# A change to a kernel

A Trainium2 kernel in Tile for eight cores. Each change is traced through the code before it is run; then its result is given, and at the end why.

## The inputs

From the reference program:

~~~python
D_MODEL = 1024
BATCH = 1
SEQ = 1024
DEPTH = 1
N_META = 16
D_CONV = D_MODEL
CONV_WIDTH = 31
HG_HEADS = 8
HG_DK = 128
HG_DV = D_MODEL // HG_HEADS
D_HK = HG_HEADS * HG_DK
D_HV = HG_HEADS * HG_DV
CHUNK = 64
EPS = 1e-6
SPLIT_SIZES = (D_CONV, D_CONV, D_CONV, D_HK, D_HK, D_HV, D_HV, D_MODEL, D_MODEL)
D_IN = D_CONV * 3 + D_HK * 2 + D_HV * 2 + D_MODEL * 2
kernel_name = "hybrid_conformer_hgrn2_gated_block"
_first_inputs = setup_float32
_narrow_inputs = setup_float32
_drawn_inputs = setup_float32
def setup_float32(seed: int = 0) -> dict:
    key = jax.random.key(0)
    ks = jax.random.split(key, 16)
    f32 = jnp.float32
    nrm = lambda k, shape, s: jax.random.normal(k, shape, f32) * s
    return {
        "x": nrm(ks[0], (BATCH, SEQ, D_MODEL), 1.0),
        "meta_tokens": nrm(ks[1], (N_META, D_MODEL), 1.0),
        "norm_g": 1.0 + nrm(ks[2], (DEPTH, D_MODEL), 0.02),
        "w_in": nrm(ks[3], (DEPTH, D_MODEL, D_IN), D_MODEL ** -0.5),
        "conv_w": nrm(ks[4], (DEPTH, CONV_WIDTH, D_CONV), CONV_WIDTH ** -0.5),
        "conv_b": nrm(ks[5], (DEPTH, D_CONV), 0.02),
        "ln_g": 1.0 + nrm(ks[6], (DEPTH, D_CONV), 0.02),
        "ln_b": nrm(ks[7], (DEPTH, D_CONV), 0.02),
        "w_conv_out": nrm(ks[8], (DEPTH, D_CONV, D_MODEL), D_CONV ** -0.5),
        "lb_logits": nrm(ks[9], (DEPTH + 1, D_HK), 0.5),
        "gnorm_g": 1.0 + nrm(ks[10], (DEPTH, D_HV), 0.02),
        "w_rec_out": nrm(ks[11], (DEPTH, D_HV, D_MODEL), D_HV ** -0.5),
        "w_out": nrm(ks[12], (DEPTH, D_MODEL, D_MODEL), D_MODEL ** -0.5),
        "final_g": 1.0 + nrm(ks[13], (D_MODEL,), 0.02),
    }
def setup_float32(seed=0):
    import zlib
    import numpy as np
    out = dict(_first_inputs(seed))
    spreads = {}
    factors = {'norm_g': 5.198,
     'conv_b': 7.996,
     'ln_g': 8.0,
     'ln_b': 8.0,
     'lb_logits': 3.279,
     'gnorm_g': 8.0,
     'final_g': 2.742}
    for name, (base, spread) in spreads.items():
        noise = np.random.default_rng([zlib.crc32(name.encode()), seed]).standard_normal(out[name].shape)
        drawn = base * np.exp(spread * noise) if base else spread * noise
        out[name] = __import__('jax').numpy.asarray(drawn.astype(out[name].dtype))
    for name, factor in factors.items():
        out[name] = (out[name] * factor).astype(out[name].dtype)
    return out
def setup_float32(seed=0):
    out = dict(_narrow_inputs(seed))
    wider = {'ln_g': 5.31, 'ln_b': 5.58, 'gnorm_g': 4.03, 'final_g': 3.09}
    for name, times in wider.items():
        mean = out[name].mean()
        out[name] = (mean + times * (out[name] - mean)).astype(out[name].dtype)
    return out
def setup_float32(seed=0):
    import zlib
    import numpy as np
    out = dict(_drawn_inputs(seed))
    spreads = {}
    factors = {}
    for name, (base, spread) in spreads.items():
        noise = np.random.default_rng([zlib.crc32(name.encode()), seed]).standard_normal(out[name].shape)
        drawn = base * np.exp(spread * noise) if base else spread * noise
        out[name] = __import__('jax').numpy.asarray(drawn.astype(out[name].dtype))
    for name, factor in factors.items():
        out[name] = (out[name] * factor).astype(out[name].dtype)
    return out
def setup_inputs():
    return {k: jnp.asarray(v).astype(jnp.bfloat16) for k, v in setup_float32(0).items()}
~~~

## The kernel

This version passes the check below.

~~~python
import numpy as np
import ml_dtypes
import concourse.tile as tile
import concourse.bass as bass
from concourse import mybir
ACT = mybir.ActivationFunctionType
ALU = mybir.AluOpType
BF = mybir.dt.bfloat16
F32 = mybir.dt.float32
I16 = mybir.dt.int16
CORES = ("core_a", "core_b", "hbm")
EPS = 1e-6
P = 128
NP = 2
TP = 512
NCH = 4
MT = 16
S_A, S_B, S_Z, S_Q, S_F, S_I, S_G, S_MC, S_MR = range(9)
def input_shard_spec():
    return {
        "conv_w": (None, None, CORES),
        "conv_b": (None, CORES),
        "gnorm_g": (None, CORES),
        "lb_logits": (None, CORES),
    }
def _consts():
    ident = np.eye(128)
    m32 = np.tile(np.eye(32), (4, 1))
    masks = []
    s = np.arange(128)[:, None] % 32
    t = np.arange(32)[None, :]
    for B in (1, 2, 4, 8, 16):
        masks.append(((t // B) % 2 == 1) & (s // B == t // B - 1))
    esel = np.zeros((128, 32))
    for k in range(31):
        esel[k, 30 - k] = 1
    fold = (np.arange(128)[:, None] % 64 == np.arange(128)[None, :] % 64)
    tab = np.concatenate([ident, m32] + masks + [esel, fold / 1024, 2 * ident], axis=1).astype(np.float32)
    return tab
def kernel(tc, ins, outs):
    nc = tc.nc
    pid = nc.sync.partition_id()
    tab = _consts()
    ctab = nc.inline_tensor(tab.astype(ml_dtypes.bfloat16), name="ctab")
    groups = [list(range(8))]
    sync_dep = mybir.DependencyInfo(mybir.DependencyClass.Sync, mybir.DependencyReason.DATA)
    ET = mybir.EngineType
    with (
        tc.sbuf_pool(name="sb", bufs=1) as sb,
        tc.psum_pool(name="pj", bufs=4) as pj,
        tc.psum_pool(name="hg", bufs=2) as hg,
        tc.psum_pool(name="tl", bufs=2) as tl,
        tc.sbuf_pool(name="wk", bufs=2) as wk,
        tc.sbuf_pool(name="w1", bufs=1) as w1,
        tc.sbuf_pool(name="xs", bufs=9) as xs,
    ):
        def T(shape, dt, name):
            return sb.tile(shape, dt, name=name)
        def PS(pool, shape, dt, name):
            return pool.tile(shape, dt, name=name, tag=pool_tag[id(pool)])
        pool_tag = {id(pj): "pj", id(hg): "hg", id(tl): "tl"}
        rc = {}
        XP = (0, 1, 2, 4, 6, 8)
        XK = [(i, k - a) for i, (a, b) in enumerate(zip(XP, XP[1:])) for k in range(a, b)]
        for k in range(5):
            rc["x", k] = T([P, 2 * (XP[k + 1] - XP[k]), 8, 64], BF, f"X{k}")
        for p in range(NP):
            for nm in ("c", "sz", "tc", "tr", "o"):
                rc[nm, p] = T([P, 8, 64], BF, f"r_{nm}{p}")
            rc["out", p] = T([P, 8, 512], BF, f"r_out{p}")
        def pace(dma, after):
            tc.add_manual_dep(dma.ins, after.ins.name, sync_dep, reason="keep the DMA queues short")
        with (
            tc.collective(replica_groups=groups, shared_outs=[t[:] for t in rc.values()], sems=len(rc)) as cc,
            tc.manual_schedule(engines={ET.PE, ET.Activation, ET.DVE, ET.Pool, ET.SP}),
        ):
            sem = {k: s for k, s in zip(rc, cc.sems)}
            todo = []
            def a2a(key, src):
                def send():
                    inc = cc.remote_dma_broadcast_einops(
                        rc[key][:], src.rearrange("p (s f) -> p s f", s=8), remote_sem=sem[key], rearrange="R P S F -> S P R F")
                    cc.wait_inc(sem[key], inc, acquire=[rc[key][:]])
                todo.append(send)
            def flush():
                while todo:
                    todo.pop(0)()
            xl = T([P, 1024], BF, "xl")
            nc.sync.dma_start(out=xl[:], in_=ins["x"][0].rearrange("(h t) n -> h t n", h=2)[:, bass.ds(pid * 64, 64), :])
            nc.scalar.preload_act_table(ACT.Silu)
            ct = T([P, tab.shape[1]], BF, "ct")
            nc.scalar.dma_start(out=ct[:], in_=ctab[:, :])
            ident = ct[:, 0:128]
            m32 = ct[:, 128:160]
            masks = {B: ct[:, 160 + 32 * i:192 + 32 * i] for i, B in enumerate((1, 2, 4, 8, 16))}
            esel = ct[:, 320:352]
            foldm = ct[:, 352:480]
            id2 = ct[:, 480:608]
            prm1 = T([16, 128], BF, "prm1")
            nc.vector.memset(prm1[:], 0.0)
            nc.scalar.dma_start(out=prm1[0:8, :], in_=ins["norm_g"][0].rearrange("(a b) -> a b", b=128))
            nc.scalar.dma_start(out=prm1[8:10, :], in_=ins["lb_logits"][:, :])
            xm = T([MT, 1024], BF, "xm")
            nc.scalar.dma_start(out=xm[:], in_=ins["meta_tokens"][:, :])
            prm = T([64, 128], BF, "prm")
            nc.vector.memset(prm[:], 0.0)
            nc.gpsimd.dma_start(out=prm[0:31, :], in_=ins["conv_w"][0])
            nc.gpsimd.dma_start(out=prm[32:40, :], in_=ins["ln_g"][0].rearrange("(a b) -> a b", b=128))
            nc.gpsimd.dma_start(out=prm[40:48, :], in_=ins["ln_b"][0].rearrange("(a b) -> a b", b=128))
            nc.gpsimd.dma_start(out=prm[48:49, :], in_=ins["conv_b"][:, :])
            nc.gpsimd.dma_start(out=prm[49:50, :], in_=ins["gnorm_g"][:, :])
            win = ins["w_in"][0].rearrange("(k p) (s n) -> p k s n", p=P, s=9)
            w = [T([P, 8, 128], BF, f"w{s}") for s in range(9)]
            def load_w(s, after=None):
                d = nc.sync.dma_start(out=w[s][:], in_=win[:, :, s, bass.ds(pid * 128, 128)])
                if after is not None:
                    pace(d, after)
            for s in (S_F, S_Q):
                load_w(s)
            wout = {}
            for nm in ("w_conv_out", "w_rec_out", "w_out"):
                wout[nm] = [T([P, 4, 1024], BF, f"{nm}{h}") for h in range(2)]
            fg = T([P, 512], BF, "fg")
            def load_late(after):
                for h in range(2):
                    pace(nc.sync.dma_start(out=fg[64 * h:64 * h + 64, :], in_=ins["final_g"][h * 512:(h + 1) * 512].unsqueeze(0).broadcast_to([64, 512])), after)
            def load_wo(i, after):
                nm, h = ("w_rec_out", "w_conv_out", "w_out")[i // 4], i % 4
                d = nc.sync.dma_start(out=wout[nm][h // 2][:, (h % 2) * 2:(h % 2) * 2 + 2, :], in_=ins[nm][0, h * 256:(h + 1) * 256, :].rearrange("(k p) n -> p k n", p=P))
                pace(d, after)
            def WO(nm, k, c0, c1):
                return wout[nm][k // 4][:, k % 4, c0:c1]
            mhalf = T([P, 8], F32, "mhalf")
            nc.vector.memset(mhalf[:], -0.5)
            ones = T([P, 128], BF, "ones")
            nc.vector.memset(ones[:], 1.0 / 1024)
            sq = T([P, 4], F32, "sq")
            rs = T([P, 2], F32, "rs")
            nc.vector.memset(sq[:], 1.0)
            junk = w1.tile([P, 512], BF, name="junk")
            junk2 = w1.tile([P, 512], BF, name="junk2")
            def stats(t, c, n):
                nc.scalar.activation(junk[0:n, :], t[:, 0:512], ACT.Square, accum_out=sq[0:n, 2 * c:2 * c + 1])
                nc.vector.scalar_tensor_tensor(junk2[0:n, :], t[:, 512:1024], 1.0, t[:, 512:1024], ALU.mult, ALU.mult, accum_out=sq[0:n, 2 * c + 1:2 * c + 2])
                nc.vector.tensor_scalar(sq[0:n, 2 * c:2 * c + 1], sq[0:n, 2 * c:2 * c + 1], sq[0:n, 2 * c + 1:2 * c + 2], 1024 * EPS, ALU.add, ALU.add)
                nc.gpsimd.tensor_tensor(rs[0:n, c:c + 1], sq[0:n, 2 * c:2 * c + 1], mhalf[0:n, 0:1], ALU.pow)
            wrm = PS(tl, [P, 512], F32, "wrm")
            def warm(n):
                for _ in range(n):
                    nc.tensor.matmul(wrm[:], lhsT=ident, rhs=ct[:, 0:512], start=True, stop=True)
            pp1 = PS(hg, [P, 16], BF, "pp1")
            nc.tensor.transpose(pp1[:], prm1[:], ct[0:16, 0:16])
            pc1 = T([P, 16], F32, "pc1")
            warm(6)
            stats(xl, 0, P)
            nc.vector.tensor_copy(pc1[:], pp1[:])
            ng = pc1[:, 0:8]
            dg = T([P, P], BF, "dg")
            nc.vector.tensor_scalar(dg[:], ident, rs[:, 0:1], 32.0, ALU.mult, ALU.mult)
            evac = []
            pxs = []
            for kq in range(4):
                px = PS(pj, [P, 2, 128], F32, "px")
                for i in range(2):
                    k = 2 * kq + i
                    nc.tensor.matmul(px[:, i, :], lhsT=xl[:, k * 128:(k + 1) * 128], rhs=dg[:], start=True, stop=True)
                pxs.append(px)
            for i in range(5):
                k0, k1 = XP[i], XP[i + 1]
                xTl = T([P, k1 - k0, 128], BF, f"xTl{i}")
                if i in (0, 2, 4):
                    ev = nc.vector.tensor_tensor(xTl[:], pxs[k0 // 2][:, k0 % 2:k0 % 2 + k1 - k0, :], ng[:, k0:k1].unsqueeze(2).broadcast_to([P, k1 - k0, 128]), ALU.mult)
                else:
                    for k in range(k0, k1):
                        ev = nc.scalar.activation(xTl[:, k - k0, :], pxs[k // 2][:, k % 2, :], ACT.Copy, scale=ng[:, k:k + 1])
                evac.append(ev)
                key = ("x", i)
                inc = cc.remote_dma_broadcast_einops(
                    rc[key][:], xTl[:].rearrange("p k (a t) -> p (k a) t", a=2), remote_sem=sem[key], repeat="R P K F -> S P K R F")
                cc.wait_inc(sem[key], inc, acquire=[rc[key][:]])
            lbd = T([P, 4], F32, "lbd")
            def bounds():
                nc.vector.tensor_tensor(lbd[:, 0:1], pc1[:, 8:9], pc1[:, 9:10], ALU.subtract)
                nc.scalar.activation(lbd[:, 0:1], lbd[:, 0:1], ACT.Tanh, scale=0.5)
                nc.vector.tensor_scalar(lbd[:, 1:2], lbd[:, 0:1], -0.25, 0.25, ALU.mult, ALU.add)
                nc.vector.tensor_scalar(lbd[:, 2:3], lbd[:, 1:2], -1.0, 1.0, ALU.mult, ALU.add)
                nc.vector.tensor_scalar(lbd[:, 3:4], lbd[:, 1:2], -1.0, None, ALU.mult)
            foldf = T([P, 128], F32, "foldf")
            pc = T([P, 64], F32, "pc")
            wv = T([P, 32], BF, "wv")
            lng, lnb = pc[:, 32:40], pc[:, 40:48]
            cb, gn = pc[:, 48:49], pc[:, 49:50]
            def params():
                nc.vector.tensor_copy(foldf[:], foldm)
                pp = PS(hg, [P, 64], BF, "pp")
                nc.tensor.transpose(pp[:], prm[:], ct[0:64, 0:64])
                nc.vector.tensor_copy(pc[:], pp[:])
                wvp = PS(tl, [P, 4, 8], F32, "wvp")
                e4 = esel[0:31, :].rearrange("k (j s) -> k s j", s=4)
                for g in range(4):
                    for s in range(4):
                        nc.tensor.matmul(wvp[32 * s:32 * s + 32, g, :], lhsT=prm[0:31, 32 * g:32 * g + 32], rhs=e4[:, s, :], start=True, stop=True)
                nc.vector.tensor_scalar(wv[:], wvp[:].rearrange("p g j -> p (g j)"), 0.5, None, ALU.mult)
            def XR(p, k):
                return rc["x", XK[k][0]][:, 2 * XK[k][1] + p, :, :].rearrange("p r t -> p (r t)")
            def mm8(ps, p, s, k0=0, k1=8):
                for k in range(k0, k1):
                    i = nc.tensor.matmul(ps[:], lhsT=w[s][:, k, :], rhs=XR(p, k), start=k == 0, stop=k == 7)
                return i
            loads = []
            def ld(after):
                if loads:
                    loads.pop(0)(after)
            def proj(p, s, mid=(), nld=(1, 1)):
                ps = PS(pj, [P, 512], F32, f"pp{s}")
                i = mm8(ps, p, s, 0, 4)
                flush()
                for fn in mid[0:1]:
                    fn()
                if nld[0]:
                    ld(i)
                i = mm8(ps, p, s, 4, 8)
                for fn in mid[1:]:
                    fn()
                if nld[1]:
                    ld(i)
                E[0]["i"] = i
                return ps
            def proj_m(ps, s):
                for k in range(8):
                    nc.tensor.matmul(ps, lhsT=w[s][:, k, :], rhs=xTm[:, k, :], start=k == 0, stop=k == 7)
            Sf = None
            E = [{}, {}]
            xTm = T([P, 8, MT], BF, "xTm")
            def meta_stats():
                stats(xm, 1, MT)
                dm = T([MT, MT], BF, "dm")
                nc.vector.tensor_scalar(dm[:], ct[0:MT, 0:MT], rs[0:MT, 1:2], 32.0, ALU.mult, ALU.mult)
                E[0].update(dm=dm)
            def meta_T():
                psm = PS(hg, [P, 8, MT], F32, "psm")
                for k in range(8):
                    nc.tensor.matmul(psm[:, k, :], lhsT=xm[:, k * 128:(k + 1) * 128], rhs=E[0]["dm"][:], start=True, stop=True)
                nc.vector.tensor_tensor(xTm[:], psm[:], ng.unsqueeze(2).broadcast_to([P, 8, MT]), ALU.mult)
            def vproj(p, mid):
                psv = PS(pj, [P, NCH, 128], F32, "psv")
                for c in range(NCH):
                    for k in range(8):
                        i = nc.tensor.matmul(psv[:, c, :], lhsT=XR(p, k)[:, c * 128:(c + 1) * 128], rhs=w[S_I][:, k, :], start=k == 0, stop=k == 7)
                    if c % 2 == 1:
                        ld(i)
                        mid[c // 2]()
                V = wk.tile([P, NCH, 128], BF, name="V")
                nc.scalar.activation(V[:], psv[:], ACT.Copy)
                E[p].update(V=V)
            def fq_phase():
                bank = {}
                for k in range(8):
                    for s in (S_F, S_Q):
                        for p in range(NP):
                            if k == 0:
                                bank[s, p] = PS(pj, [P, 512], F32, f"fq{s}{p}")
                            i = mm8(bank[s, p], p, s, k, k + 1)
                    if k == 1:
                        meta_T()
                    elif k == 2:
                        params()
                    elif k == 3:
                        meta_f()
                    if k % 2 == 1:
                        ld(i)
                for p in range(NP):
                    off = MT if p == 0 else 0
                    if p == 1:
                        E[p].update(th=wk.tile([P, TP], F32, name="th"))
                    E[p].update(off=off, L=TP + off)
                    nc.scalar.activation(E[p]["th"][:, off:], bank[S_F, p][:], ACT.Tanh, scale=0.5)
                    if p == 0:
                        fk(0)
                for p in range(NP):
                    q = wk.tile([P, TP], BF, name="q")
                    nc.scalar.activation(q[:], bank[S_Q, p][:], ACT.Silu)
                    E[p].update(q=q)
                fk(1)
            def meta_f():
                pm = PS(hg, [P, MT], F32, "pm")
                proj_m(pm[:], S_F)
                th = wk.tile([P, TP + MT], F32, name="th")
                nc.scalar.activation(th[:, 0:MT], pm[:], ACT.Tanh, scale=0.5)
                E[0].update(th=th)
            def meta_v():
                pm = PS(hg, [MT, 128], F32, "pmv")
                for k in range(8):
                    nc.tensor.matmul(pm[:], lhsT=xTm[:, k, :], rhs=w[S_I][:, k, :], start=k == 0, stop=k == 7)
                vm = T([MT, 128], BF, "vm")
                nc.scalar.activation(vm[:], pm[:], ACT.Copy)
                E[0].update(vm=vm)
            def fk(p):
                off, L, th = (E[p][n] for n in ("off", "L", "th"))
                f = T([P, L], F32, f"f{p}")
                KS = T([P, L], BF, f"KS{p}")
                nc.vector.tensor_scalar(KS[:], th[:], 1.0, lbd[:, 3:4], ALU.subtract, ALU.mult)
                nc.vector.tensor_scalar(f[:], th[:], lbd[:, 1:2], lbd[:, 2:3], ALU.mult, ALU.add)
                E[p].update(f=f, KS=KS)
            def qp(p):
                QP = T([P, TP], BF, f"QP{p}")
                nc.vector.tensor_tensor(QP[:], E[p]["q"][:], E[p]["f"][:, E[p]["off"]:], ALU.mult)
                E[p].update(QP=QP)
            def levels(p):
                nonlocal Sf
                off, f, KS, q = (E[p][n] for n in ("off", "f", "KS", "q"))
                A = wk.tile([P, NCH, 128], BF, name="A")
                nc.gpsimd.memset(A[:], 0.0)
                Ac = T([P, NCH, 32], BF, f"Ac{p}")
                def low(qq):
                    at = PS(hg, [P, NCH, 32], F32, "at")
                    for c in range(NCH):
                        for j in range(4):
                            o0 = c * 128 + 32 * j
                            nc.tensor.matmul(at[32 * j:32 * j + 32, c, :], lhsT=KS[:, off + o0:off + o0 + 32], rhs=qq[:, o0:o0 + 32], start=True, stop=True)
                    return at
                at = low(q)
                qp(p)
                QP = E[p]["QP"]
                nc.vector.tensor_tensor(Ac[:], at[:], m32.unsqueeze(1).broadcast_to([P, NCH, 32]), ALU.mult)
                yield
                D, o = f, off
                for B in (1, 2, 4, 8, 16, 32, 64):
                    n = TP // (2 * B)
                    if B <= 16:
                        at = low(QP)
                    elif B == 32:
                        e = PS(hg, [P, NCH, 32], F32, "e32")
                        for c in range(NCH):
                            for j in (0, 64):
                                o0 = c * 128 + j
                                nc.tensor.matmul(e[j:j + 32, c, :], lhsT=KS[:, off + o0:off + o0 + 32], rhs=QP[:, o0 + 32:o0 + 64], start=True, stop=True)
                        nc.scalar.activation(A[0:32, :, 32:64], e[0:32], ACT.Copy)
                        nc.scalar.activation(A[64:96, :, 96:128], e[64:96], ACT.Copy)
                    else:
                        e = PS(hg, [64, NCH, 64], F32, "e64")
                        for c in range(NCH):
                            o0 = c * 128
                            nc.tensor.matmul(e[:, c, :], lhsT=KS[:, off + o0:off + o0 + 64], rhs=QP[:, o0 + 64:o0 + 128], start=True, stop=True)
                        nc.scalar.activation(A[0:64, :, 64:128], e[:], ACT.Copy)
                    mo = o if B <= 8 else 0
                    nk = n + (mo // 2)
                    Dk = D[:, o - mo:].rearrange("p (n two) -> p n two", two=2)
                    Dx = D[:, o:].rearrange("p (n two) -> p n two", two=2)
                    k0 = off if B > 8 else 0
                    KV = KS[:, k0:].rearrange("p (n two b) -> p n two b", two=2, b=B)
                    QV = QP[:].rearrange("p (n two b) -> p n two b", two=2, b=B)
                    nc.gpsimd.tensor_tensor(KV[:, :, 0, :], KV[:, :, 0, :], Dk[:, :, 1].unsqueeze(2).broadcast_to([P, nk, B]), ALU.mult)
                    nc.vector.tensor_tensor(QV[:, :, 1, :], QV[:, :, 1, :], Dx[:, :, 0].unsqueeze(2).broadcast_to([P, n, B]), ALU.mult)
                    D2 = T([P, nk], F32, f"D{p}_{B}")
                    nc.vector.tensor_tensor(D2[:], Dk[:, :, 0], Dk[:, :, 1], ALU.mult)
                    if B <= 16:
                        nc.vector.copy_predicated(Ac[:], masks[B].bitcast(I16).unsqueeze(1).broadcast_to([P, NCH, 32]), at[:])
                    D, o = D2, mo // 2
                    yield
                    if B == 8 and p == 0:
                        kt = PS(hg, [MT, 128], BF, "ktm")
                        nc.tensor.transpose(kt[:], KS[:, 0:MT], ident)
                        ktm = T([MT, 128], BF, "ktms")
                        nc.scalar.activation(ktm[:], kt[:], ACT.Copy)
                        E[0].update(ktm=ktm)
                    if B == 16 and p == 0:
                        um = PS(hg, [P, 128], F32, "um")
                        nc.tensor.matmul(um[:], lhsT=E[0]["ktm"][:], rhs=E[0]["vm"][:], start=True, stop=True)
                        Sf = T([P, 128], F32, "S0")
                        nc.vector.tensor_copy(Sf[:], um[:])
                for j in range(4):
                    nc.gpsimd.tensor_copy(A[32 * j:32 * j + 32, :, 32 * j:32 * j + 32], Ac[32 * j:32 * j + 32])
                E[p].update(A=A, D=D)
                kt = PS(hg, [P, NCH, 128], BF, "kt")
                for c in range(NCH):
                    nc.tensor.transpose(kt[:, c, :], KS[:, off + c * 128:off + (c + 1) * 128], ident)
                KT = wk.tile([P, NCH, 128], BF, name="KT")
                nc.scalar.activation(KT[:], kt[:], ACT.Copy)
                E[p].update(KT=KT)
                yield
            def states(p):
                nonlocal Sf
                QP, V, A, D, KT = (E[p][n] for n in ("QP", "V", "A", "D", "KT"))
                U = PS(hg, [P, NCH, 128], F32, "U")
                for c in range(NCH):
                    nc.tensor.matmul(U[:, c, :], lhsT=KT[:, c, :], rhs=V[:, c, :], start=True, stop=True)
                Sbs = []
                for c in range(NCH):
                    Sb = T([P, 128], BF, f"Sb{p}{c}")
                    nc.scalar.activation(Sb[:], Sf[:], ACT.Copy)
                    Sbs.append(Sb)
                    if not (p == NP - 1 and c == NCH - 1):
                        S2 = T([P, 128], F32, f"S{p}{c}")
                        nc.vector.scalar_tensor_tensor(S2[:], Sf[:], D[:, c:c + 1], U[:, c, :], ALU.mult, ALU.add)
                        Sf = S2
                E[p].update(Sbs=Sbs)
            def outs_mm(p):
                QP, V, A, Sbs = (E[p][n] for n in ("QP", "V", "A", "Sbs"))
                O = PS(hg, [P, NCH, 128], F32, "O")
                for c in range(NCH):
                    nc.tensor.matmul(O[:, c, :], lhsT=A[:, c, :], rhs=V[:, c, :], start=True, stop=False)
                    nc.tensor.matmul(O[:, c, :], lhsT=QP[:, c * 128:(c + 1) * 128], rhs=Sbs[c][:], start=False, stop=True)
                ob = wk.tile([P, NCH, 128], BF, name="ob")
                nc.scalar.activation(ob[:], O[:], ACT.Copy)
                o2 = w1.tile([P, NCH, 128], BF, name="o2")
                nc.vector.tensor_tensor(o2[:], ob[:], ob[:], ALU.mult)
                os_ = T([P, NCH], F32, f"os{p}")
                nc.vector.reduce_sum(os_[:], o2[:], axis=mybir.AxisListType.X)
                nc.vector.tensor_scalar(os_[:], os_[:], 1.0 / 128, EPS, ALU.mult, ALU.add)
                orr = T([P, NCH], F32, f"or{p}")
                nc.gpsimd.tensor_tensor(orr[:], os_[:], mhalf[:, 0:NCH], ALU.pow)
                E[p].update(ob=ob, orr=orr)
            def odiag(p):
                ob, orr = (E[p][n] for n in ("ob", "orr"))
                ds = []
                for c in range(NCH):
                    d = wk.tile([P, 128], BF, name=f"do{c}")
                    nc.vector.tensor_scalar(d[:], ident, orr[:, c:c + 1], None, ALU.mult)
                    ds.append(d)
                E[p].update(ds=ds)
            def osend(p):
                ob, ds, sg = (E[p][n] for n in ("ob", "ds", "sg"))
                oT = PS(hg, [P, TP], F32, "oT")
                for c in range(NCH):
                    nc.tensor.matmul(oT[:, c * 128:(c + 1) * 128], lhsT=ob[:, c, :], rhs=ds[c][:], start=True, stop=True)
                og = wk.tile([P, TP], BF, name="og")
                nc.vector.scalar_tensor_tensor(og[:], oT[:], gn, sg[:], ALU.mult, ALU.mult)
                a2a(("o", p), og[:])
            H = 32
            def glu_meta():
                aw = T([P, H + TP], BF, "aw0")
                nc.gpsimd.memset(aw[:, 0:H - MT], 0.0)
                pm2 = PS(tl, [P, 4, 128], F32, "pm2")
                proj_m(pm2[:, 0, 0:MT], S_A)
                proj_m(pm2[:, 1, 0:MT], S_B)
                tbm = T([P, MT], F32, "tbm")
                nc.scalar.activation(tbm[:], pm2[:, 1, 0:MT], ACT.Tanh, scale=0.5)
                nc.vector.scalar_tensor_tensor(aw[:, H - MT:H], tbm[:], 1.0, pm2[:, 0, 0:MT], ALU.add, ALU.mult)
                E[0].update(aw=aw)
            def glu(p, mid1=(), mid2=()):
                psb = proj(p, S_B, mid1, (p == 0, 1))
                tb = wk.tile([P, TP], BF, name="tb")
                nc.scalar.activation(tb[:], psb[:], ACT.Tanh, scale=0.5)
                psa = proj(p, S_A, mid2, (p == 1, 0))
                if p == 0:
                    glu_meta()
                    aw = E[0]["aw"]
                else:
                    aw = T([P, H + TP], BF, "aw1")
                    nc.gpsimd.tensor_copy(aw[:, 0:H], E[0]["aw"][:, TP:TP + H])
                nc.vector.scalar_tensor_tensor(aw[:, H:], tb[:], 1.0, psa[:], ALU.add, ALU.mult)
                ad = nc.dram_tensor(f"ad{p}", [P, H + TP], BF)
                nc.sync.dma_start(out=ad[:, :], in_=aw[:])
                ld(E[0]["i"])
                a4 = wk.tile([P, 4, 540], BF, name="a4")
                for s in range(4):
                    nc.sync.dma_start(out=a4[32 * s:32 * s + 32], in_=ad[:, 4 - s:544 - s].rearrange("(g c) t -> c g t", g=4))
                E[p].update(a4=a4)
            def zgate(p, mid=()):
                ps = proj(p, S_Z, mid)
                sz = wk.tile([P, TP], BF, name="sz")
                nc.scalar.activation(sz[:], ps[:], ACT.Silu)
                a2a(("sz", p), sz[:])
            def ggate(p, mid=()):
                ps = proj(p, S_G, mid, (1, 0))
                sg = T([P, TP], BF, f"sg{p}")
                nc.scalar.activation(sg[:], ps[:], ACT.Silu)
                E[p].update(sg=sg)
            def conv(p, mid=()):
                a4 = E[p]["a4"]
                cp = PS(pj, [P, TP], F32, "cp")
                for j in range(8):
                    for g in range(4):
                        i = nc.tensor.matmul(cp[32 * g:32 * g + 32, :], lhsT=w4[:, g * 8 + j, :], rhs=a4[:, g, 28 - 4 * j:28 - 4 * j + TP], start=j == 0, stop=j == 7)
                    if j == 3:
                        flush()
                        if mid:
                            mid[0]()
                        ld(i)
                for fn in mid[1:]:
                    fn()
                ld(i)
                cs = wk.tile([P, TP], BF, name="cs")
                nc.scalar.activation(cs[:], cp[:], ACT.Identity, bias=cb)
                a2a(("c", p), cs[:])
            def mgate(p, nm, s, mid=()):
                ps = proj(p, s, mid)
                tg = wk.tile([P, TP], BF, name=f"tg_{nm}")
                nc.scalar.activation(tg[:], ps[:], ACT.Tanh, scale=0.5)
                a2a((nm, p), tg[:])
            def ln_mu(p):
                cR = rc["c", p]
                mu = PS(tl, [P, 64], F32, "mu")
                for r in range(8):
                    nc.tensor.matmul(mu[:], lhsT=ones[:], rhs=cR[:, r, :], start=r == 0, stop=r == 7)
                mus = T([P, 64], F32, f"mus{p}")
                nc.vector.tensor_copy(mus[:], mu[:])
                d = xs.tile([P, 8, 64], BF, name="d", tag="x")
                nc.vector.tensor_tensor(d[:], cR[:], mus[:].unsqueeze(1).broadcast_to([P, 8, 64]), ALU.subtract)
                d2 = xs.tile([P, 8, 64], BF, name="d2", tag="x")
                nc.vector.tensor_tensor(d2[:], d[:], d[:], ALU.mult)
                E[p].update(d=d, d2=d2)
            def ln_var(p):
                d2 = E[p]["d2"]
                var = PS(tl, [64, 1], F32, "var")
                for r in range(8):
                    nc.tensor.matmul(var[:], lhsT=d2[:, r, :], rhs=ones[:, 0:1], start=r == 0, stop=r == 7)
                ve = T([64, 1], F32, f"ve{p}")
                nc.vector.tensor_scalar(ve[:], var[:], EPS, None, ALU.add)
                rv = T([64, 1], F32, f"rv{p}")
                nc.gpsimd.tensor_tensor(rv[:], ve[:], mhalf[0:64, 0:1], ALU.pow)
                rvb = T([64, 128], F32, f"rvb{p}")
                nc.vector.tensor_scalar(rvb[:], rv[:].broadcast_to([64, 128]), 1024.0, None, ALU.mult)
                E[p].update(rvb=rvb)
            def ln_rp(p):
                d, rvb = E[p]["d"], E[p]["rvb"]
                rp = PS(tl, [P, 64], F32, "rp")
                nc.tensor.matmul(rp[:], lhsT=rvb[:], rhs=foldf[0:64, 0:64], start=True, stop=True)
                y = xs.tile([P, 8, 64], BF, name="y", tag="x")
                nc.vector.tensor_tensor(y[:], d[:], rp[:].unsqueeze(1).broadcast_to([P, 8, 64]), ALU.mult)
                sl = xs.tile([P, 8, 64], BF, name="sl", tag="x")
                for r in range(8):
                    nc.scalar.activation(sl[:, r, :], y[:, r, :], ACT.Silu, scale=lng[:, r:r + 1], bias=lnb[:, r:r + 1])
                E[p].update(sl=sl)
            def ln_cg(p):
                sl = E[p]["sl"]
                cg = T([P, 8, 64], BF, f"cg{p}")
                nc.vector.tensor_tensor(cg[:], sl[:], rc["sz", p][:], ALU.mult)
                E[p].update(cg=cg)
            def ymm(p, src, wn, name, g, add=None, mid=None):
                res = []
                for hf in range(2):
                    ps = PS(pj, [P, 4, 64], F32, "py")
                    for j in range(4):
                        c0 = (4 * hf + j) * 128
                        for r in range(8):
                            nc.tensor.matmul(ps[:, j, :], lhsT=WO(wn, r, c0, c0 + 128), rhs=src[:, r, :], start=r == 0, stop=r == 7)
                    m = xs.tile([P, 4, 64], BF, name=name, tag="x")
                    nc.vector.scalar_tensor_tensor(m[:], g[:, 4 * hf:4 * hf + 4, :], 1.0, ps[:], ALU.add, ALU.mult)
                    if add is not None:
                        mg = xs.tile([P, 4, 64], BF, name="mg", tag="x")
                        nc.vector.tensor_tensor(mg[:], m[:], add[hf][:], ALU.add)
                        m = mg
                    res.append(m)
                    if mid and hf == 0:
                        mid()
                return res
            def yr(p):
                E[p].update(mr=ymm(p, rc["o", p], "w_rec_out", "mr", rc["tr", p]))
            def yc(p, mid=None):
                E[p].update(mg=ymm(p, E[p]["cg"], "w_conv_out", "mc", rc["tc", p], add=E[p]["mr"], mid=mid))
            def wo(p):
                mg = E[p]["mg"]
                ph = PS(tl, [P, 512], F32, "ph")
                R = slice(64 * p, 64 * p + 64)
                for h in range(2):
                    nc.tensor.matmul(ph[64 * h:64 * h + 64, :], lhsT=id2[R, R], rhs=xl[R, h * 512:(h + 1) * 512], start=True, stop=False)
                for j in range(8):
                    for h in range(2):
                        nc.tensor.matmul(ph[64 * h:64 * h + 64, :], lhsT=mg[j // 4][:, j % 4, :], rhs=WO("w_out", j, h * 512, (h + 1) * 512), start=False, stop=j == 7)
                ss = T([P, 1], F32, f"ss{p}")
                jk = xs.tile([P, 512], BF, name="junk3", tag="x")
                nc.scalar.activation(jk[:], ph[:], ACT.Square, accum_out=ss[:])
                E[p].update(ph=ph, ss=ss)
            def fin(p):
                ph, ss = E[p]["ph"], E[p]["ss"]
                pf = PS(hg, [P, 1], F32, "pf")
                nc.tensor.matmul(pf[:], lhsT=foldf[:], rhs=ss[:], start=True, stop=True)
                rr = T([P, 1], F32, f"rr{p}")
                nc.vector.tensor_scalar(rr[:], pf[:], 4 * EPS, None, ALU.add)
                rq = T([P, 1], F32, f"rq{p}")
                nc.gpsimd.tensor_tensor(rq[:], rr[:], mhalf[:, 0:1], ALU.pow)
                fo = xs.tile([P, 512], BF, name="fo", tag="x")
                nc.vector.scalar_tensor_tensor(fo[:], ph[:], rq[:], fg[:], ALU.mult, ALU.mult)
                key = ("out", p)
                inc = cc.remote_dma_broadcast_einops(rc[key][:], fo[:], remote_sem=sem[key], repeat="R P F -> S P R F")
                cc.wait_inc(sem[key], inc, acquire=[rc[key][:]])
                for hh in range(2):
                    nc.sync.dma_start(
                        out=outs[0][0, p * TP:(p + 1) * TP, hh * 512:(hh + 1) * 512].rearrange("(r t) n -> t r n", r=8),
                        in_=rc[key][64 * hh:64 * hh + 64])
            warm(5)
            meta_stats()
            bounds()
            load = lambda s: lambda after: load_w(s, after)
            loads += [load(s) for s in (S_I, S_B, S_A, S_Z, S_G, S_MC, S_MR)]
            loads += [lambda after, i=i: load_wo(i, after) for i in range(12)]
            loads.append(load_late)
            fq_phase()
            g0, g1 = levels(0), levels(1)
            n0, n1 = (lambda: next(g0)), (lambda: next(g1))
            st = [n0, n1]
            meta_v()
            vproj(0, st)
            vproj(1, st)
            w4 = T([P, 32, 32], BF, "wcv")
            nc.vector.tensor_tensor(w4[:], wv[:].unsqueeze(2).broadcast_to([P, 32, 32]), m32.unsqueeze(1).broadcast_to([P, 32, 32]), ALU.mult)
            glu(0, st, st)
            glu(1, st, st)
            zgate(0, st)
            ggate(0, st)
            conv(0, st)
            states(0)
            zgate(1)
            outs_mm(0)
            conv(1)
            states(1)
            odiag(0)
            ggate(1)
            osend(0)
            outs_mm(1)
            mgate(0, "tr", S_MR)
            odiag(1)
            ln_mu(0)
            mgate(0, "tc", S_MC, [lambda: osend(1)])
            ln_var(0)
            mgate(1, "tr", S_MR, [lambda: ln_mu(1)])
            ln_rp(0)
            mgate(1, "tc", S_MC, [lambda: ln_var(1)])
            ln_cg(0)
            flush()
            yr(0)
            ln_rp(1)
            yc(0)
            ln_cg(1)
            yr(1)
            wo(0)
            yc(1, lambda: fin(0))
            wo(1)
            fin(1)
~~~

## The check

Each version is built for the chip and then run in the instruction-level simulator with its race detector on. The run must end, and the outputs must be finite and agree with the reference within bounds. A version can fail by a data race, a semaphore race, a deadlock, NaN or inf, wrong values, a read of memory that it has not written, or a refusal by the build. The simulator fills memory that was never written with NaN and refuses most reads of bytes that still belong to an earlier tile. Tile gives a tile its slot at its first write; tiles of one tag take their slots in the order in which the code first writes them, while other ready work may be reordered; a deadlock over slots is found when the kernel is built. The race detector takes semaphore waits and drains, with what follows from them, as order. Queue order serves between TensorE's matmuls and transposes, except in the row-tile case below; on another engine it does not order a compute instruction's write after an earlier compute instruction's read, whatever the distance. It also counts as data races, when nothing orders them, two engines on one PSUM bank and 32-partition quadrant, reads included; two matmuls from different row tiles of one tiling mode into one bank and quadrant; and two Pool instructions in which different Q7 cores both read or both write the same 16 partitions, the cores being counted from each operand's start partition. A wait on an engine's compute instruction covers its earlier compute instructions. Most reads of SBUF or PSUM bytes last written under another tensor's name are refused, padding included.

## Change 1, to the kernel above

~~~diff
--- before.py
+++ after.py
@@ -3,6 +3,8 @@
 import concourse.tile as tile
 import concourse.bass as bass
 from concourse import mybir
+from concourse.libnrt import ArmIdentity
+from concourse.replica_groups import crosses_d2d, dma_engine_bitmask_d2d
 ACT = mybir.ActivationFunctionType
 ALU = mybir.AluOpType
 BF = mybir.dt.bfloat16
@@ -563,6 +565,20 @@
                 jk = xs.tile([P, 512], BF, name="junk3", tag="x")
                 nc.scalar.activation(jk[:], ph[:], ACT.Square, accum_out=ss[:])
                 E[p].update(ph=ph, ss=ss)
+            def to_rank0(p, src):
+                key = ("out", p)
+                at = {a.logical: a.pa for a in (ArmIdentity(k, n=128) for k in range(128))}
+                for arm in tc.SwitchCoreId([ET.Pool, ET.SP], n=128):
+                    r = arm.logical % 8
+                    chip = [at[arm.logical - r + i] for i in range(8)]
+                    mask = [dma_engine_bitmask_d2d() if crosses_d2d(c.pnc, chip[0].pnc) else 0xFFFF for c in chip]
+                    cc.remote_dma(rc[key][:, r, :], src[:], remote_sem=sem[key], pid=chip[0].pnc, routing_id=chip[0].rid, dma_engine_mask=mask[r])
+                    if r == 0:
+                        cc.wait_inc(sem[key], sum(m.bit_count() for m in mask), acquire=[rc[key][:]])
+                        for hh in range(2):
+                            nc.sync.dma_start(
+                                out=outs[0][0, p * TP:(p + 1) * TP, hh * 512:(hh + 1) * 512].rearrange("(r t) n -> t r n", r=8),
+                                in_=rc[key][64 * hh:64 * hh + 64])
             def fin(p):
                 ph, ss = E[p]["ph"], E[p]["ss"]
                 pf = PS(hg, [P, 1], F32, "pf")
@@ -574,12 +590,7 @@
                 fo = xs.tile([P, 512], BF, name="fo", tag="x")
                 nc.vector.scalar_tensor_tensor(fo[:], ph[:], rq[:], fg[:], ALU.mult, ALU.mult)
                 key = ("out", p)
-                inc = cc.remote_dma_broadcast_einops(rc[key][:], fo[:], remote_sem=sem[key], repeat="R P F -> S P R F")
-                cc.wait_inc(sem[key], inc, acquire=[rc[key][:]])
-                for hh in range(2):
-                    nc.sync.dma_start(
-                        out=outs[0][0, p * TP:(p + 1) * TP, hh * 512:(hh + 1) * 512].rearrange("(r t) n -> t r n", r=8),
-                        in_=rc[key][64 * hh:64 * hh + 64])
+                to_rank0(p, fo)
             warm(5)
             meta_stats()
             bounds()
~~~

### Trace

1. Hunks in order.
 - Hunk 1 imports `ArmIdentity`, `crosses_d2d` and `dma_engine_bitmask_d2d`. No buffer is touched.
 - Hunk 2 adds `to_rank0(p, src)`. It touches `rc["out", p]` ([128, 8, 512] bf16), `sem["out", p]`, `outs[0]`, and the Pool and SP streams through 128 arms.
 - Hunk 3 removes from `fin` the broadcast, its `wait_inc` and the two output DMAs, and calls `to_rank0(p, fo)` instead.
 - Tags, PSUM pools and tile shapes are unchanged.

2. Shapes of the send. `rc[key][:, r, :]` is [128, 512] bf16 and `src[:]` is `fo`, [128, 512] bf16. For r = 0 the destination covers bytes 0 to 1023 of each partition's row, for r = 3 bytes 3072 to 4095, and for r = 7 bytes 7168 to 8191. The row has 8 x 512 x 2 = 8192 bytes. The eight slices are disjoint and together cover the tile, so no access runs past it and no two cores write the same bytes.

3. Which core is addressed? For arm 0, r = 0 and `chip` lists logical 0 to 7. For arm 5, r = 5 and `arm.logical - r` is 0, so the list is the same. For arm 127, r = 7 and the list is 120 to 127. The highest index, 120 + 7 = 127, exists in `at`. Every core of a group of eight addresses its own `chip[0]`, which matches `groups = [list(range(8))]`.

4. Do the increments meet the wait? Rank r sends with `dma_engine_mask=mask[r]`, whose entry is all 16 engines on the near side and the d2d mask on the far side. Rank 0 waits for `sum(m.bit_count() for m in mask)`, one term per sender, its own 16 included, since a core compared with itself does not cross. The Trainium skill states that each participating DMA engine's last descriptor posts a strongly ordered +1, so a full count implies that all the data landed. With one increment for each masked engine, the sum is exactly the total. A partial subset of senders cannot reach it, because each contributes only its own mask count. `sem["out", 0]` and `sem["out", 1]` are separate keys, so the halves do not mix. How the builder keeps the expected value across 16 receiving arms is not printed, and nothing rests on it here.

5. Is the removed wait replaced before the read? On r = 0 the order is `remote_dma`, then `cc.wait_inc(sem[key], ..., acquire=[rc[key][:]])`, then the two SP reads of `rc[key][64 * hh:64 * hh + 64]`. The acquire names the whole tile, so both reads lie behind it. For hh = 0 partitions 0 to 63 are read, and for hh = 1 partitions 64 to 127. With p = 0 rows 0 to 511 are written and with p = 1 rows 512 to 1023, each in two column halves of 512. On rank 0 all 1024 x 1024 outputs are therefore written, from bytes the senders wrote. On other ranks `rc[key]` is neither received nor read, so no stale read happens there.

6. Could `fo` lose its slot while the send reads it? Tag "x" has nine slots. `fin(0)` runs as `mid` after the first half of `yc(1)`. The tiles first written after `fo` of p = 0 are the second `mc`, the second `mg`, `junk3` of p = 1 and `fo` of p = 1, which is four. The slot does not come round again before the end, so reuse is no issue.

7. Could the arms stall the two engines? Pool reaches the p = 0 switch after the `pow` that produces `rq`. The send needs `fo`, which DVE makes from `rq`, `ph` and `fg`. SP's earlier work is the `xl` load, weight loads, `fg`, and the `ad`/`a4` traffic, all issued long before. Pool's later work is `rq` for p = 1 and the p = 1 send. If rank 0's Pool waits for all eight p = 0 sends, the other ranks reach those sends without needing any later p = 1 work from rank 0: by then all a2a data has been issued in `flush()` before `yr(0)`. No cycle appears.

8. Operand legality. The source and destination are SBUF and no PSUM operand enters the arms. The DMA keeps partitions in dim 0, with a contiguous 1024-byte run behind it, so the partition rule of the Trainium skill is met.

9. What of `outs[0]` on the other seven cores? Before the change, every core received all eight slices and ran
 `out=outs[0][0, p * TP:(p + 1) * TP, hh * 512:(hh + 1) * 512]...`
 without a condition. After it, those two DMAs stand under `if r == 0:`. Arms 1 to 7 issue only `cc.remote_dma`. No other line of the kernel writes `outs`, so on seven of eight cores the output tensor keeps its initial contents for both p.

10. Does any printed line make rank 0's copy the only result? `input_shard_spec` describes inputs only. No printed spec says that the output is held on one core, and `outs[0]` is indexed with the full shape on each core, as a replicated output would be. The lines that decide which cores' outputs are compared are not printed. If all are compared, memory never written reads as NaN under the stated fill. If only the first core's is read, the change is sound by steps 2 to 8.

11. Weighing. The transport has no fault on any schedule traced: disjoint slices, a count that needs every sender, and an acquire before the reads. The remaining exposure is certain in its facts: seven cores never write their output. The forecast is that those outputs turn up as NaN, with real room for a pass if the result is taken from rank 0 alone, which is what the careful addressing of `chip[0]` aims at.

Verdict before the run: it produces NaN or inf (chance of passing: 48 in 100).

### Result

The version passed the check.

## Why change 1 passed

A near version read memory that it had not written, or went out of bounds:

~~~text
concourse.bass_interp.WorkerFailure: Worker process crashed during simulation: 2 (exit code 1), 3 (exit code 1), 4 (exit code 1), 5 (exit code 1), 6 (exit code 1), 8 (exit code 1)
Worker 2 raised RuntimeError: Attempt to read data for sbuf tensor r_out0_127 (id: 16) accessed memory that's uninitialized
(The other workers' errors are in this exception's `raised`, and on stderr.)
~~~

From that version to this one:

~~~diff
--- before.py
+++ after.py
@@ -566,7 +566,8 @@
                 nc.scalar.activation(jk[:], ph[:], ACT.Square, accum_out=ss[:])
                 E[p].update(ph=ph, ss=ss)
-            def to_rank0(key, src):
+            def to_rank0(p, src):
+                key = ("out", p)
                 at = {a.logical: a.pa for a in (ArmIdentity(k, n=128) for k in range(128))}
-                for arm in tc.SwitchCoreId([ET.Pool], n=128):
+                for arm in tc.SwitchCoreId([ET.Pool, ET.SP], n=128):
                     r = arm.logical % 8
                     chip = [at[arm.logical - r + i] for i in range(8)]
@@ -575,4 +576,8 @@
                     if r == 0:
                         cc.wait_inc(sem[key], sum(m.bit_count() for m in mask), acquire=[rc[key][:]])
+                        for hh in range(2):
+                            nc.sync.dma_start(
+                                out=outs[0][0, p * TP:(p + 1) * TP, hh * 512:(hh + 1) * 512].rearrange("(r t) n -> t r n", r=8),
+                                in_=rc[key][64 * hh:64 * hh + 64])
             def fin(p):
                 ph, ss = E[p]["ph"], E[p]["ss"]
@@ -586,9 +591,5 @@
                 nc.vector.scalar_tensor_tensor(fo[:], ph[:], rq[:], fg[:], ALU.mult, ALU.mult)
                 key = ("out", p)
-                to_rank0(key, fo)
-                for hh in range(2):
-                    nc.sync.dma_start(
-                        out=outs[0][0, p * TP:(p + 1) * TP, hh * 512:(hh + 1) * 512].rearrange("(r t) n -> t r n", r=8),
-                        in_=rc[key][64 * hh:64 * hh + 64])
+                to_rank0(p, fo)
             warm(5)
             meta_stats()
~~~

The version passes because the two output DMAs moved together with the receive. In `to_rank0`, `if r == 0:` holds both `cc.wait_inc(sem[key], ..., acquire=[rc[key][:]])` and the `nc.sync.dma_start` pair that reads `rc[key][64 * hh:64 * hh + 64]`. By default `cc.wait_inc` itself holds no engine. It makes this core's later accesses to the acquired buffer wait for the count, and inside the arm that is the arm's own total, which needs every sender's masked engines. `ET.SP` in `tc.SwitchCoreId([ET.Pool, ET.SP], n=128)` lets the reads stand there.

The easiest place to break was a read on a core that receives nothing. The senders all address `chip[0]`, so only rank 0's `r_out` tiles are filled. The near version kept the two DMAs in `fin`, after the switch, on every core. Its message says that worker 2 read `r_out0_127`, which is uninitialized; the name begins with `r_out0`, the name given to `rc["out", 0]`. That is a refusal of never-written memory, the rule the check states, and the moved lines remove that read.

The pass also shows that unwritten `outs[0]` on the other ranks does not fail this check. How outputs are gathered is not printed.

The trace in hindsight. Step 11 and the verdict went wrong; step 10 had left both readings open. Steps 2 to 6 had closed the transport, yet step 11 ranked the other cores' output as the failure: "The remaining exposure is certain in its facts: seven cores never write their output." The fact holds, but the inference that those outputs are compared had no line behind it. What the print did show is that the addressing of `chip[0]` and the guard `if r == 0:` fit a result taken from rank 0, and no printed line compares the other ranks, so a pass was at least as likely.

Step 7 treated the declaration as something at which Pool might wait: "If rank 0's Pool waits for all eight p = 0 sends". By default `cc.wait_inc` executes nothing, so Pool is not held there; the conclusion of no cycle stands. Step 4's count agrees with the code. Step 6's count of four later tiles omits nothing that reaches nine slots: after `fo` come the second `mc` and `mg`, `junk3` and `fo`.

To carry over. When a broadcast to all cores becomes a send to one rank, check that every read of the receive buffer stands under the same rank test as the `wait_inc` that acquires it.
